# A change to a kernel

A Trainium2 kernel in raw Bass for eight cores. Each change is traced through the code before it is run; then its result is given, and at the end why.

## The inputs

From the reference program:

~~~python
D_MODEL = 2048
BATCH = 2
SEQ = 8192
DEPTH = 1
D_MIX = D_MODEL
HEAD_DIM = 128
D_A = D_MIX // 2
D_B = D_MIX - D_A
N_HEADS_A = D_A // HEAD_DIM
CHUNK = 128
CONV_W = 3
D_FF = 5632
D_IN = 2 * D_A + 3 * D_B
LN_EPS = 1e-5
ALPHA = float((2 * DEPTH) ** 0.25)
BETA = float((8 * DEPTH) ** -0.25)
def setup_inputs(seed: int = 0) -> dict:
    key = jax.random.key(seed)
    ks = jax.random.split(key, 24)
    f32 = jnp.float32
    n = lambda k, shape, s: jax.random.normal(k, shape, f32) * s
    L = DEPTH
    return {
        "x": jax.random.normal(ks[0], (BATCH, SEQ, D_MODEL), f32),
        "ffa_gate": n(ks[1], (L, D_MODEL, D_FF), D_MODEL ** -0.5),
        "ffa_up": n(ks[2], (L, D_MODEL, D_FF), D_MODEL ** -0.5),
        "ffa_down": n(ks[3], (L, D_FF, D_MODEL), BETA * D_FF ** -0.5),
        "ln_a_g": 1.0 + n(ks[4], (L, D_MODEL), 0.01),
        "ln_a_b": n(ks[5], (L, D_MODEL), 0.01),
        "w_in": n(ks[6], (L, D_MODEL, D_IN), D_MODEL ** -0.5),
        "b_in": n(ks[7], (L, D_IN), 0.01),
        "w_s": n(ks[8], (L, N_HEADS_A, CHUNK, CHUNK), 0.5 * CHUNK ** -0.5),
        "b_s": 1.0 + n(ks[9], (L, N_HEADS_A, CHUNK), 0.01),
        "ln_v_g": 1.0 + n(ks[10], (L, D_A), 0.01),
        "ln_v_b": n(ks[11], (L, D_A), 0.01),
        "conv_w": n(ks[12], (L, CONV_W, D_B), CONV_W ** -0.5),
        "w_out": n(ks[13], (L, D_MIX, D_MODEL), BETA * D_MIX ** -0.5),
        "b_out": n(ks[14], (L, D_MODEL), 0.01),
        "ln_m_g": 1.0 + n(ks[15], (L, D_MODEL), 0.01),
        "ln_m_b": n(ks[16], (L, D_MODEL), 0.01),
        "ffc_gate": n(ks[17], (L, D_MODEL, D_FF), D_MODEL ** -0.5),
        "ffc_up": n(ks[18], (L, D_MODEL, D_FF), D_MODEL ** -0.5),
        "ffc_down": n(ks[19], (L, D_FF, D_MODEL), BETA * D_FF ** -0.5),
        "ln_c_g": 1.0 + n(ks[20], (L, D_MODEL), 0.01),
        "ln_c_b": n(ks[21], (L, D_MODEL), 0.01),
    }
~~~

## The kernel

This version passes the check below. Parts that the changes do not touch are left out, as marked.

~~~python
import numpy as np
import concourse.bass as bass
import concourse.mybir as mybir
from concourse.bass_utils import run_bass_kernel_spmd
F32 = mybir.dt.float32
BF16 = mybir.dt.bfloat16
AF = mybir.ActivationFunctionType
ALU = mybir.AluOpType
ALPHA = float(2.0 ** 0.25)
LN_EPS = 1e-5
D, F, SEQ, BATCH, NCORES = 2048, 5632, 8192, 2, 8
DA = D // 2
DB = D - DA
NH = DA // 128
NG = DB // 128
DIN = 2 * DA + 3 * DB
KD = D // 128
NTOK = BATCH * SEQ // NCORES
NP = 2
TP = NTOK // NP
HALO = 2
C0 = 8
W = C0 + TP
TWO = ((C0, 512), (C0 + 512, 512))
THREE = tuple((C0 - HALO + 342 * i, 342) for i in range(3))
assert 3 * 342 == TP + HALO
GROUPS = (2, 3, 3, 3)
FIRST = (0, 2, 5, 8)
LASTG = len(GROUPS) - 1
RING = 49152
NSEM = 6
LAG = 2
NPAIR = KD // 2
LNAT = (3, 4, 6, 7, 9, 10, 12, 13)
SKEW = (("g", 0, 0), ("u", 0, 0), ("g", 1, 0), ("g", 0, 1), ("u", 0, 1), ("g", 1, 1), ("u", 1, 0), ("u", 1, 1))
OCG = ((0, 1, 2, 3), (1, 2, 3, 0))
COLS = {}
NCC = 0
for _nm, _n in (("lnag", KD), ("lnmg", KD), ("lnab", KD), ("lnmb", KD), ("lncg", KD), ("lncb", KD), ("bout", KD),
                ("bu", NH), ("bB", NG), ("bC", NG), ("bX", NG), ("cw", 3 * NG), ("gv", NH), ("bv", NH), ("hm", 1)):
    COLS[_nm] = NCC
    NCC += _n
HID = 12 * W * 2
WORK = HID + 4 * 3 * 342 * 4
Y0, U0 = 0, 8 * TP * 2
VG0 = U0 + 4 * 512 * 4
NB0 = VG0 + 4 * 512 * 4
H0 = 16 * TP * 2
assert NB0 + 4 * 512 * 2 <= WORK and H0 + 2 * W * 4 <= WORK and 2 * 4096 >= 2 * TP * 4
def subs(P, w):
    return THREE if (P, w) == (0, "a") else TWO
class Prog:
    def __init__(self, seen):
        self.seen = seen
        self.table, self.count, self.owner = {}, {}, {}
        nc = self.nc = bass.Bass("TRN2", target_bir_lowering=False)
        dt = lambda n, s: nc.dram_tensor(n, s, F32, kind="ExternalInput")
# ... lines 58 to 67 left out
        self.outT = nc.dram_tensor("outT", [D, NTOK], F32, kind="ExternalOutput")
        sb = nc.alloc_sbuf_tensor
        self.res = sb("res", [128, KD, W], F32)
        self.act = sb("act", [128, KD, W], BF16)
        self.work = sb("work", [128, WORK // 2], BF16)
        self.ring = sb("ring", [128, RING // 2], BF16)
        self.rbsq = sb("rbsq", [128, 2, 4, 512], BF16)
        self.rs = sb("rs", [128, 512], F32)
        self.cpp = sb("cppsb", [128, NCC], F32)
        self.cpa = sb("cpasb", [128, 4 * KD], F32)
        self.k2 = sb("k2", [128, NH, 128], F32)
        self.wT = sb("wTbf", [128, NH * 128], BF16)
        self.vrow = sb("vrow", [128, DA], BF16)
        self.ones_m = sb("ones_m", [128, 128], BF16)
        self.ones_1 = sb("ones_1", [128, 128], BF16)
        self.st = sb("vstat", [128, 16, 6], F32)
        self.sm = sb("vsmall", [128, 8, 16], F32)
        self.carry = sb("carry", [128, NG, 2], F32)
        self.ps = [nc.alloc_psum_tensor(f"ps{i}", [128, 512], F32) for i in range(8)]
        flat = self.res[:].rearrange("p k n -> p (k n)")
        self.wst = flat[:, 0:NH * 128]
        self.ones_f = flat[:, 1024:1152]
        self.brow = [flat[0:1, 2048 + 1024 * i:3072 + 1024 * i] for i in range(3)]
        self.bmid = flat[0:1, 6144:6656].bitcast(BF16)
        self.blow = flat[0:1, 6656:7168].bitcast(BF16)
        sem = nc.alloc_semaphore
        self.s_acc = sem("acc_done")
        self.s_act = sem("act_done")
        self.s_dve = sem("dve_done")
        self.s_mask = sem("mask_done")
        self.s_sum = sem("pair_sums_done")
        self.s_pan = [sem(f"panel{i}_loaded") for i in range(NSEM)]
        self.s_x = {(P, si): sem(f"x{P}{si}_act_loaded") for P in range(NP) for si in range(len(subs(P, "a")))}
        self.s_xres = {(P, si): sem(f"x{P}{si}_res_loaded") for P in range(NP) for si in range(len(subs(P, "a")))}
        self.s_out = {(P, s): sem(f"out{P}{s}_stored") for P in range(NP) for s in range(2)}
        self.s_cpp = sem("cols_loaded")
        self.s_bvin = sem("bvin_loaded")
        self.s_bs = sem("bs_loaded")
        self.s_ws = sem("ws_loaded")
        self.s_vrow = sem("vrow_placed")
        self.panels = []
        self.panel_no = {}
        self.lay_panels()
        self.nbank = 0
        self.nstat = 0
        self.freed = {}
        self.bank_of = {}
        self.slot_of = {}
        self.pend = []
        self.ngroup = 0
    def mark(self, sem, *names):
        n = self.count[sem] = self.count.get(sem, 0) + 1
        for nm in names:
            assert self.owner.setdefault(nm, sem) == sem, nm
            self.table[nm] = n
        return 1
    def at(self, *name):
        return self.seen[name] if self.seen else 1
    def hid(self, k, c, n):
        return self.work[:, k * W + c:k * W + c + n]
    def wf(self, off, n):
        return self.work[:, off // 2:off // 2 + 2 * n].bitcast(F32)
    def sg(self, si, mm, n):
        return self.wf(HID + 4 * n * (4 * si + mm), n)
    def y(self, slot, c, n):
        o = Y0 // 2 + slot * TP + c - C0
        return self.work[:, o:o + n]
    def u(self, hh):
        return self.wf(U0 + 2048 * hh, 512)
    def vg(self, tc):
        return self.wf(VG0 + 2048 * tc, 512)
    def nb(self, tc):
        return self.work[:, NB0 // 2 + 512 * tc:NB0 // 2 + 512 * (tc + 1)]
    def hrow(self, g):
        return self.wf(H0 + 4 * W * (g % 2), W)
    def conv(self, g):
        flat = self.rbsq[:].rearrange("p s c n -> p (s c n)")
        return flat[:, 2 * TP * (g % 2):2 * TP * (g % 2 + 1)].bitcast(F32)
    def col(self, name, i=0):
        o = COLS[name] + i
        return self.cpp[:, o:o + 1]
# ... lines 149 to 155 left out
        before = [i for i, p in enumerate(self.panels) if p["last"] and p["lo"] < hi and lo < p["hi"]]
# ... lines 157 to 164 left out
        for P in range(NP):
# ... lines 166 to 182 left out
                    self.add_panel((P, "X", half), win[:, b + 2 * DB:b + 2 * DB + 256], KD, 256)
                    self.add_panel((P, "B", half), win[:, b:b + 256], KD, 256)
                for key, cg in ((0, 0), (1, 1), (2, 2), (3, 3), (4, 0)):
                    self.add_panel((P, "O", key), wo[:, cg * 512:(cg + 1) * 512], KD, 512)
    def x_cols(self, P, c, n):
        o = HALO + P * TP + c - C0
        return self.xT.ap()[:, o:o + n].rearrange("(k p) n -> p k n", p=128)
    def sp(self):
        sp = self.nc.sync
        sp.dma_start(out=self.cpp[:], in_=self.cpp_d.ap()).then_inc(self.s_cpp, 16)
        sp.dma_start(out=self.brow[0], in_=self.bvin_d.ap()).then_inc(self.s_bvin, 16)
        sp.dma_start(out=self.wst, in_=self.wsT_d.ap()).then_inc(self.s_ws, 16)
        sp.dma_start(out=self.k2[:].rearrange("p h t -> p (h t)"), in_=self.bs_d.ap().partition_broadcast(128)).then_inc(self.s_bs, 16)
        sp.wait_ge(self.s_dve, self.at("bias_low"))
        sp.dma_start(out=self.vrow[1:2, :], in_=self.bmid).then_inc(self.s_vrow, 16)
        sp.dma_start(out=self.vrow[2:3, :], in_=self.blow).then_inc(self.s_vrow, 16)
        sp.wait_ge(self.s_vrow, 32)
        sp.wait_ge(self.s_dve, self.at("wT"))
        sp.wait_ge(self.s_acc, self.at("rw", 1))
        for si, (c, n) in enumerate(THREE):
            sp.dma_start(out=self.res[:, :, c:c + n], in_=self.x_cols(0, c, n)).then_inc(self.s_xres[0, si], 16)
        for P in range(NP):
            for s, (c, n) in enumerate(TWO):
                for q in range(4):
                    sp.wait_ge(self.s_act, self.at("ln_out", P, "c", s, 4 * q + 3))
                    o = P * TP + c - C0
                    dst = self.outT.ap()[512 * q:512 * (q + 1), o:o + n].rearrange("(k p) n -> p k n", p=128)
                    sp.dma_start(out=dst, in_=self.res[:, 4 * q:4 * q + 4, c:c + n]).then_inc(self.s_out[P, s], 16)
                if P + 1 < NP:
                    sp.wait_ge(self.s_out[P, s], 64)
                    sp.dma_start(out=self.res[:, :, c:c + n], in_=self.x_cols(P + 1, c, n)).then_inc(self.s_xres[P + 1, s], 16)
        for s in range(2):
            sp.wait_ge(self.s_out[NP - 1, s], 64)
    def pool_x(self, P, si):
        c, n = subs(P, "a")[si]
        self.nc.gpsimd.dma_start(out=self.act[:, :, c:c + n], in_=self.x_cols(P, c, n)).then_inc(self.s_x[P, si], 16)
    def pool(self):
        pool = self.nc.gpsimd
        self.pool_x(0, 0)
        for n, p in enumerate(self.panels):
            self.pool_sums(max([self.at("panel_used", i) for i in p["before"]], default=0))
            for i in p["before"]:
                pool.wait_ge(self.s_acc, self.at("panel_used", i))
            pool.dma_start(out=p["view"], in_=p["src"].rearrange("(k p) n -> p k n", p=128)).then_inc(self.s_pan[n % NSEM], 16)
            if n == 1:
                self.pool_x(0, 1)
                self.pool_x(0, 2)
                pool.wait_ge(self.s_ws, 16)
                for h in range(NH):
                    v = self.wst[:, h * 128:(h + 1) * 128]
                    pool.affine_select(out=v, in_=v, pattern=[[1, 128]], compare_op=ALU.is_ge, fill=0.0, base=0,
                                       channel_multiplier=-1).then_inc(self.s_mask, 1)
            if p["key"][1:] == ("c", "d", LASTG, 3) and p["key"][0] + 1 < NP:
                P = p["key"][0] + 1
                pool.wait_ge(self.s_acc, self.at("up", P - 1, "c", 10, 1, 3))
                self.pool_x(P, 0)
                self.pool_x(P, 1)
        self.pool_sums(None)
    def pool_sums(self, used):
        while self.sums:
            P, w, si, q = self.sums[0]
            if used is not None and self.at(*self.made(P, w, si, 2 * q + 1)[0]) > used:
                return
            self.sums.pop(0)
            self.pool_sum(P, w, si, q)
    def made(self, P, w, si, pos):
        if w == "m":
            cc = self.out_order(si)[pos][1]
            return ("out_ps", P, si, cc), ("w_out", P, si, cc), cc
        return ("down_ps", P, w, LASTG, si, pos), ("down", P, w, LASTG, si, pos), pos
    def pool_sum(self, P, w, si, q):
        pool = self.nc.gpsimd
        c, n = subs(P, w)[si]
        ca = self.made(P, w, si, 2 * q)[2]
        slot = (self.sum_no[P, w, si, q]) % 2
        before = self.slot_before[P, w, si, q]
        if before:
            pool.wait_ge(self.s_acc, self.at("sumsq", *before))
        pool.wait_ge(self.s_dve, self.at(*self.made(P, w, si, 2 * q + 1)[1]))
        pool.tensor_tensor(out=self.rbsq[:, slot, 2, 0:n], in0=self.res[:, ca, c:c + n], in1=self.res[:, ca + 1, c:c + n],
                           op=ALU.add).then_inc(self.s_sum, self.mark("sum", ("added", P, w, si, q)))
        pool.wait_ge(self.s_act, self.at("squared", P, w, si, 2 * q + 1))
        pool.tensor_tensor(out=self.rbsq[:, slot, 3, 0:n], in0=self.rbsq[:, slot, 0, 0:n], in1=self.rbsq[:, slot, 1, 0:n],
                           op=ALU.add).then_inc(self.s_sum, self.mark("sum", ("squares_added", P, w, si, q)))
    def take_bank(self, name, sem, *evicted):
        b = self.nbank % 4
        self.nbank += 1
        before = self.freed.get(b)
        self.freed[b] = (sem,) + evicted
        self.bank_of[name] = b
        return self.ps[b], before
    def pe_panel(self, key, first):
        n = self.panel_no[key]
        if first:
            self.nc.tensor.wait_ge(self.s_pan[n % NSEM], 16 * (n // NSEM + 1))
        return n, self.panels[n]["view"]
    def pe(self):
        pe = self.nc.tensor
        pe.wait_ge(self.s_dve, self.at("ones"))
        for P in range(NP):
            self.pe_ffn(P, "a")
            self.pe_mixer(P)
            self.pe_ffn(P, "c")
        self.pe_stat(0)
    def pe_stat(self, keep=LAG):
        pe = self.nc.tensor
        while self.pend and self.pend[0][-1] + keep <= self.ngroup:
# ... lines 290 to 301 left out
            pe.matmul(self.ps[b][:, 0:n], self.ones_m[:], self.rbsq[:, slot, 2, 0:n], start=(q == 0),
                      stop=(q == NPAIR - 1)).then_inc(self.s_acc, self.mark("acc", ("sum", P, w, si, q)))
            pe.wait_ge(self.s_sum, self.at("squares_added", P, w, si, q))
            pe.matmul(self.ps[b + 1][:, 0:n], self.ones_m[:], self.rbsq[:, slot, 3, 0:n], start=(q == 0),
                      stop=(q == NPAIR - 1)).then_inc(self.s_acc, self.mark("acc", ("sumsq", P, w, si, q)))
    def pe_gate_up(self, P, w, kind, j, si):
        pe = self.nc.tensor
        c, n = subs(P, w)[si]
        pn, view = self.pe_panel((P, w, kind, j), si == 0)
        for mm in range(4):
# ... lines 312 to 322 left out
            for k in range(KD):
                if fresh and w == "c":
                    pe.wait_ge(self.s_act, self.at("ln_out", P, "m", si, k))
                i = pe.matmul(ps[:, 0:n], view[:, k, mm * 128:(mm + 1) * 128], self.act[:, k, c:c + n],
                              start=(k == 0), stop=(k == KD - 1))
            i.then_inc(self.s_acc, self.mark("acc", name, ("panel_used", pn)))
            self.pe_stat(0)
    def pe_down(self, P, w, g, cg, si):
# ... lines 331 to 334 left out
        for c4 in range(4):
# ... lines 336 to 340 left out
            for k in range(kk):
                if cc == 0:
                    pe.wait_ge(self.s_dve, self.at("hid", P, w, FIRST[g] + k // 4, si, k % 4))
                i = pe.matmul(ps[:, 0:n], view[:, k, c4 * 128:(c4 + 1) * 128], self.hid(k, c, n), start=(k == 0), stop=(k == kk - 1))
            i.then_inc(self.s_acc, self.mark("acc", name, ("panel_used", pn)))
            self.ngroup += 1
            self.pe_stat()
# ... lines 348 to 375 left out
    def pe_rowsums(self):
        pe = self.nc.tensor
        pe.wait_ge(self.s_mask, NH)
        for i in range(2):
            pe.matmul(self.ps[4 + i][:, 0:512], self.ones_f, self.wst[:, i * 512:(i + 1) * 512], start=True,
                      stop=True).then_inc(self.s_acc, self.mark("acc", ("rw", i)))
            self.freed[4 + i] = (self.s_dve, "k2", 4 * i + 3)
    def pe_mix(self, P, p, s):
        pe = self.nc.tensor
        pe.wait_ge(self.s_dve, self.at("v_norm", P, p, s, 3))
        for hh in range(4):
            h = 4 * p + hh
            pe.wait_ge(self.freed[4 + hh][0], self.at(*self.freed[4 + hh][1:]))
            for tc in range(4):
                i = pe.matmul(self.ps[4 + hh][:, tc * 128:(tc + 1) * 128], self.nb(tc)[:, hh * 128:(hh + 1) * 128],
                              self.wT[:, h * 128:(h + 1) * 128], start=True, stop=True)
            i.then_inc(self.s_acc, self.mark("acc", ("mix", P, p, s, hh)))
            self.freed[4 + hh] = (self.s_dve, "y_mix", P, p, s, hh)
    def pe_mixer(self, P):
        pe = self.nc.tensor
        last = None
        for p, s in ((0, 0), (0, 1), (1, 0), (1, 1)):
            c, n = TWO[s]
            pn, view = self.pe_panel((P, "U", p), s == 0)
            for hh in range(4):
# ... lines 401 to 404 left out
                for k in range(KD):
                    if p == 0 and hh == 0:
                        pe.wait_ge(self.s_act, self.at("ln_out", P, "a", s + 1 if P == 0 else s, k))
                    i = pe.matmul(ps[:, 0:n], view[:, k, hh * 128:(hh + 1) * 128], self.act[:, k, c:c + n],
                                  start=(k == 0), stop=(k == KD - 1))
                i.then_inc(self.s_acc, self.mark("acc", name, ("panel_used", pn)))
                self.pe_stat(0)
                if hh == 1 and last:
# ... lines 413 to 416 left out
            for tc in range(4):
# ... lines 418 to 429 left out
                pe.matmul(ps[:, 0:512], self.ones_1[:], self.vrow[:, p * 512:(p + 1) * 512], start=False,
                          stop=True).then_inc(self.s_acc, self.mark("acc", ("v_ps", P, p, s, tc), ("panel_used", pn)))
            last = (p, s)
        for half in range(4):
            for jq in range(2):
                g = 2 * half + jq
                for kind in ("C", "X"):
                    pn, view = self.pe_panel((P, kind, half), jq == 0)
                    for si, (c, n) in enumerate(subs(P, "a")):
# ... lines 439 to 445 left out
                        for k in range(KD):
                            i = pe.matmul(ps[:, 0:n], view[:, k, jq * 128:(jq + 1) * 128], self.act[:, k, c:c + n],
                                          start=(k == 0), stop=(k == KD - 1))
                        i.then_inc(self.s_acc, self.mark("acc", name, ("panel_used", pn)))
                    if last:
                        self.pe_mix(P, *last)
                        last = None
            for jq in range(2):
                g = 2 * half + jq
                pn, view = self.pe_panel((P, "B", half), jq == 0)
                for s, (c, n) in enumerate(TWO):
# ... lines 457 to 460 left out
                    for k in range(KD):
                        i = pe.matmul(ps[:, 0:n], view[:, k, jq * 128:(jq + 1) * 128], self.act[:, k, c:c + n],
                                      start=(k == 0), stop=(k == KD - 1))
                    i.then_inc(self.s_acc, self.mark("acc", name, ("panel_used", pn)))
        for s in range(2):
            for pos, cc in self.out_order(s):
                self.pe_out(P, s, pos, cc)
    def out_order(self, s):
        return [(4 * i + c4, 4 * cg + c4) for i, cg in enumerate(OCG[s]) for c4 in range(4)]
    def pe_out(self, P, s, pos, cc):
        pe = self.nc.tensor
        c, n = TWO[s]
        c4 = cc % 4
        key = 4 if s == 1 and cc < 4 else cc // 4
        pn, view = self.pe_panel((P, "O", key), c4 == 0 and (s == 0 or key == 4))
        name = ("out_ps", P, s, cc)
        ps, before = self.take_bank(name, self.s_dve, "w_out", P, s, cc)
        if before:
            pe.wait_ge(before[0], self.at(*before[1:]))
        for k in range(KD):
            if pos == 0 and k < 8:
                pe.wait_ge(self.s_dve, self.at("y_a", P, k // 4, s, k % 4))
            elif pos == 0:
                pe.wait_ge(self.s_dve, self.at("y_b", P, k - 8, s))
            i = pe.matmul(ps[:, 0:n], view[:, k, c4 * 128:(c4 + 1) * 128], self.y(k, c, n), start=(k == 0), stop=(k == KD - 1))
        i.then_inc(self.s_acc, self.mark("acc", name, ("panel_used", pn)))
        self.ngroup += 1
        self.pe_stat()
        if pos % 2:
            self.pend.append((P, "m", s, n, pos // 2, self.ngroup))
    def amark(self, *name):
        return self.mark("act", name)
    def act_(self):
        act = self.nc.scalar
        act.wait_ge(self.s_dve, self.at("cols"))
        for P in range(NP):
            self.act_ffn(P, "a", (P - 1, "c", 1) if P else None)
            self.act_mixer(P, (P, "a", len(subs(P, "a")) - 1))
            self.act_ffn(P, "c", (P, "m", 1))
        self.act_ln_head(NP - 1, "c", 1)
        for q in range(KD // 2):
            self.act_ln(NP - 1, "c", 1, q)
    def act_stat(self, P, w, si, pos, cc, *made):
        act = self.nc.scalar
        c, n = subs(P, w)[si]
        slot = self.slot_of[P, w, si, pos // 2]
        act.wait_ge(self.s_dve, self.at(*made))
        before = self.slot_before[P, w, si, pos // 2]
        if before:
            act.wait_ge(self.s_sum, self.at("squares_added", *before))
        act.activation(out=self.rbsq[:, slot, pos % 2, 0:n], in_=self.res[:, cc, c:c + n], func=AF.Square).then_inc(
            self.s_act, self.amark("squared", P, w, si, pos))
    def act_ln_head(self, P, w, si):
        act = self.nc.scalar
        c, n = subs(P, w)[si]
        b = self.bank_of["stat", P, w, si]
        act.wait_ge(self.s_acc, self.at("sum", P, w, si, NPAIR - 1))
        if self.ln_before[P, w, si]:
            act.wait_ge(self.s_dve, self.at("ln_rstd", *self.ln_before[P, w, si]))
        act.activation(out=self.rs[:, 0:n], in_=self.ps[b][:, 0:n], func=AF.Square).then_inc(self.s_act, self.amark("ln_msq", P, w, si))
        act.wait_ge(self.s_dve, self.at("ln_var", P, w, si))
        act.activation(out=self.rs[:, 0:n], in_=self.rs[:, 0:n], func=AF.Sqrt).then_inc(self.s_act, self.amark("ln_std", P, w, si))
    def act_ln(self, P, w, si, q):
        act = self.nc.scalar
        c, n = subs(P, w)[si]
        for cc in (2 * q, 2 * q + 1):
            t = self.res[:, cc, c:c + n]
            out = t if w == "c" else self.act[:, cc, c:c + n]
            act.wait_ge(self.s_dve, self.at("ln_t", P, w, si, q))
            act.activation(out=out, in_=t, func=AF.Identity, bias=self.col(f"ln{w}b", cc),
                           scale=self.col(f"ln{w}g", cc)).then_inc(self.s_act, self.amark("ln_out", P, w, si, cc))
    def act_silu(self, P, w, j, si, mm):
        act = self.nc.scalar
        n = subs(P, w)[si][1]
        act.wait_ge(self.s_acc, self.at("gate", P, w, j, si, mm))
        if j:
            act.wait_ge(self.s_dve, self.at("hid", P, w, j - 1, si, mm))
        elif w == "c":
            act.wait_ge(self.s_dve, self.at("y_b", P, NG - 1, 1))
            act.wait_ge(self.s_act, self.at("c_row", P, NG - 1, len(subs(P, "a")) - 1))
        elif P:
            act.wait_ge(self.s_dve, self.at("hid", P - 1, "c", 10, 1, 3))
        act.activation(out=self.sg(si, mm, n), in_=self.ps[self.bank_of["gate", P, w, j, si, mm]][:, 0:n],
                       func=AF.Silu).then_inc(self.s_act, self.amark("silu", P, w, j, si, mm))
    def act_silus(self, P, w, j, si):
        for mm in range(4):
            self.act_silu(P, w, j, si, mm)
    def act_ffn(self, P, w, late):
        ns = len(subs(P, w))
        for g, npair in enumerate(GROUPS):
            for j in range(FIRST[g], FIRST[g] + npair):
                if g == 0 and ns == 2:
                    continue
                for si in range(ns):
                    self.act_silus(P, w, j, si)
            if g == 0 and ns == 2:
                self.act_silu(P, w, 0, 0, 0)
                self.act_ln_head(*late)
                for mm in range(1, 4):
                    self.act_silu(P, w, 0, 0, mm)
                for q in range(KD // 2):
                    self.act_ln(*late, q)
                self.act_silus(P, w, 1, 0)
                self.act_silus(P, w, 0, 1)
                self.act_silus(P, w, 1, 1)
        for si in range(ns):
            for cc in range(KD):
                self.act_stat(P, w, si, cc, cc, "down", P, w, LASTG, si, cc)
                if si:
                    self.act_beside(P, w, si - 1, cc)
    def act_beside(self, P, w, si, pos):
        if pos == 2:
            self.act_ln_head(P, w, si)
        if pos in LNAT:
            q = LNAT.index(pos)
            if q:
                self.act_ln(P, w, si, q - 1)
        if pos == KD - 1:
            self.act_ln(P, w, si, len(LNAT) - 1)
    def act_mixer(self, P, late):
        act = self.nc.scalar
        self.act_ln_head(*late)
        before = None
        for p, s in ((0, 0), (0, 1), (1, 0), (1, 1)):
            for hh in range(4):
                act.wait_ge(self.s_acc, self.at("u_ps", P, p, s, hh))
                if before:
                    act.wait_ge(self.s_dve, self.at("y_a", P, *before, hh))
                act.activation(out=self.u(hh), in_=self.ps[self.bank_of["u_ps", P, p, s, hh]][:, 0:512], func=AF.Gelu_apprx_tanh,
                               bias=self.col("bu", 4 * p + hh)).then_inc(self.s_act, self.amark("u", P, p, s, hh))
            for tc in range(4):
                if before is None:
                    self.act_ln(*late, 2 * tc)
                    self.act_ln(*late, 2 * tc + 1)
                act.wait_ge(self.s_acc, self.at("v_ps", P, p, s, tc))
                if before:
                    act.wait_ge(self.s_dve, self.at("y_a", P, *before, tc))
                act.activation(out=self.vg(tc), in_=self.ps[self.bank_of["v_ps", P, p, s, tc]][:, 0:512],
                               func=AF.Gelu_apprx_tanh).then_inc(self.s_act, self.amark("v", P, p, s, tc))
            act.wait_ge(self.s_dve, self.at("v_var", P, p, s))
            act.activation(out=self.sm[:, 5, :], in_=self.sm[:, 4, :], func=AF.Sqrt).then_inc(self.s_act, self.amark("v_std", P, p, s))
            before = (p, s)
        for g in range(NG):
            for si, (c, n) in enumerate(subs(P, "a")):
                act.wait_ge(self.s_acc, self.at("C", P, g, si))
                if g >= 2:
                    act.wait_ge(self.s_dve, self.at("tap2", P, g - 2))
                else:
                    act.wait_ge(self.s_dve, self.at("y_a", P, 1, 1, 3))
                act.activation(out=self.hrow(g)[:, c:c + n], in_=self.ps[self.bank_of["C", P, g, si]][:, 0:n], func=AF.Identity,
                               bias=self.col("bC", g)).then_inc(self.s_act, self.amark("c_row", P, g, si))
        for s in range(2):
            for pos, cc in self.out_order(s):
                self.act_stat(P, "m", s, pos, cc, "w_out", P, s, cc)
                if s:
                    self.act_beside(P, "m", 0, pos)
    def dmark(self, *name):
        return self.mark("dve", name)
    def dve(self):
        self.dve_setup()
        for P in range(NP):
            self.dve_ffn(P, "a", (P - 1, "c", 1) if P else None)
            self.dve_mixer(P, (P, "a", len(subs(P, "a")) - 1))
            self.dve_ffn(P, "c", (P, "m", 1))
        self.dve_ln_head(NP - 1, "c", 1)
        self.dve_ln_scale(NP - 1, "c", 1)
        for q in range(KD // 2):
            self.dve_ln(NP - 1, "c", 1, q)
    def dve_setup(self):
        dve = self.nc.vector
        dve.memset(self.ones_f, 1.0).then_inc(self.s_dve, self.dmark("ones_f"))
        dve.memset(self.vrow[:], 0.0).then_inc(self.s_dve, self.dmark("vrow0"))
        dve.memset(self.ones_1[:], 1.0).then_inc(self.s_dve, self.dmark("ones_1"))
        dve.memset(self.ones_m[:], 1.0 / D).then_inc(self.s_dve, self.dmark("ones"))
        dve.wait_ge(self.s_cpp, 16)
        dve.tensor_scalar(out=self.cpa[:], in0=self.cpp[:, 0:4 * KD], scalar1=ALPHA, scalar2=None,
                          op0=ALU.mult).then_inc(self.s_dve, self.dmark("scaled"))
        dve.wait_ge(self.s_dve, self.at("scaled"))
        dve.tensor_tensor(out=self.cpa[:, 2 * KD:3 * KD], in0=self.cpa[:, 2 * KD:3 * KD],
                          in1=self.cpp[:, COLS["bout"]:COLS["bout"] + KD], op=ALU.add).then_inc(self.s_dve, self.dmark("cols"))
        b0, b1, b2 = self.brow
        dve.wait_ge(self.s_bvin, 16)
        dve.wait_ge(self.s_dve, self.at("vrow0"))
        dve.tensor_copy(out=self.vrow[0:1, :], in_=b0).then_inc(self.s_dve, self.dmark("bias_hi"))
        dve.wait_ge(self.s_dve, self.at("bias_hi"))
        dve.tensor_tensor(out=b1, in0=b0, in1=self.vrow[0:1, :], op=ALU.subtract).then_inc(self.s_dve, self.dmark("bias_r1"))
        dve.wait_ge(self.s_dve, self.at("bias_r1"))
        dve.tensor_copy(out=self.bmid, in_=b1).then_inc(self.s_dve, self.dmark("bias_mid"))
        dve.wait_ge(self.s_dve, self.at("bias_mid"))
        dve.tensor_tensor(out=b2, in0=b1, in1=self.bmid, op=ALU.subtract).then_inc(self.s_dve, self.dmark("bias_r2"))
        dve.wait_ge(self.s_dve, self.at("bias_r2"))
        dve.tensor_copy(out=self.blow, in_=b2).then_inc(self.s_dve, self.dmark("bias_low"))
        dve.wait_ge(self.s_mask, NH)
        dve.tensor_copy(out=self.wT[:], in_=self.wst).then_inc(self.s_dve, self.dmark("wT"))
    def dve_k2(self):
        dve = self.nc.vector
        dve.wait_ge(self.s_bs, 16)
        for h in range(NH):
            dve.wait_ge(self.s_acc, self.at("rw", h // 4))
            dve.scalar_tensor_tensor(out=self.k2[:, h, :], in0=self.ps[4 + h // 4][:, (h % 4) * 128:(h % 4 + 1) * 128],
                                     scalar=self.col("bv", h), in1=self.k2[:, h, :], op0=ALU.mult,
                                     op1=ALU.add).then_inc(self.s_dve, self.dmark("k2", h))
    def dve_ln_head(self, P, w, si):
        dve = self.nc.vector
        c, n = subs(P, w)[si]
        b = self.bank_of["stat", P, w, si]
        dve.wait_ge(self.s_acc, self.at("sumsq", P, w, si, NPAIR - 1))
        dve.wait_ge(self.s_act, self.at("ln_msq", P, w, si))
        dve.scalar_tensor_tensor(out=self.rs[:, 0:n], in0=self.ps[b + 1][:, 0:n], scalar=LN_EPS, in1=self.rs[:, 0:n], op0=ALU.add,
                                 op1=ALU.subtract).then_inc(self.s_dve, self.dmark("ln_var", P, w, si))
    def dve_ln_scale(self, P, w, si):
        dve = self.nc.vector
        n = subs(P, w)[si][1]
        b = self.bank_of["stat", P, w, si]
        dve.wait_ge(self.s_act, self.at("ln_std", P, w, si))
        dve.wait_ge(self.s_dve, self.at("ln_var", P, w, si))
        dve.reciprocal(out=self.ps[b + 1][:, 0:n], in_=self.rs[:, 0:n]).then_inc(self.s_dve, self.dmark("ln_rstd", P, w, si))
        dve.wait_ge(self.s_dve, self.at("ln_rstd", P, w, si))
    def dve_ln(self, P, w, si, q):
        dve = self.nc.vector
        c, n = subs(P, w)[si]
        b = self.bank_of["stat", P, w, si]
        t = self.res[:, 2 * q:2 * q + 2, c:c + n]
        mean = self.ps[b][:, 0:n].unsqueeze(1).to_broadcast([128, 2, n])
        rstd = self.ps[b + 1][:, 0:n].unsqueeze(1).to_broadcast([128, 2, n])
        dve.wait_ge(self.s_act, self.at("squared", P, w, si, KD - 1))
        dve.wait_ge(self.s_sum, self.at("squares_added", P, w, si, NPAIR - 1))
        dve.tensor_tensor(out=t, in0=t, in1=mean, op=ALU.subtract).then_inc(self.s_dve, self.dmark("ln_cen", P, w, si, q))
        dve.wait_ge(self.s_dve, self.at("ln_cen", P, w, si, q))
        dve.tensor_tensor(out=t, in0=t, in1=rstd, op=ALU.mult).then_inc(self.s_dve, self.dmark("ln_t", P, w, si, q))
    def dve_beside(self, P, w, si, pos):
        if pos == 2:
            self.dve_ln_head(P, w, si)
        if pos == LNAT[0]:
            self.dve_ln_scale(P, w, si)
        if pos in LNAT:
            self.dve_ln(P, w, si, LNAT.index(pos))
    def dve_hid(self, P, w, j, si, mm):
        dve = self.nc.vector
        c, n = subs(P, w)[si]
        g = max(i for i in range(len(GROUPS)) if FIRST[i] <= j)
        k = 4 * (j - FIRST[g]) + mm
        dve.wait_ge(self.s_act, self.at("silu", P, w, j, si, mm))
        dve.wait_ge(self.s_acc, self.at("up", P, w, j, si, mm))
        dve.scalar_tensor_tensor(out=self.hid(k, c, n), in0=self.sg(si, mm, n), scalar=0.5,
                                 in1=self.ps[self.bank_of["up", P, w, j, si, mm]][:, 0:n], op0=ALU.mult,
                                 op1=ALU.mult).then_inc(self.s_dve, self.dmark("hid", P, w, j, si, mm))
    def dve_down(self, P, w, g, si, cc):
        dve = self.nc.vector
        c, n = subs(P, w)[si]
        t = self.res[:, cc, c:c + n]
        ps = self.ps[self.bank_of["down_ps", P, w, g, si, cc]][:, 0:n]
        dve.wait_ge(self.s_acc, self.at("down_ps", P, w, g, si, cc))
        if g:
            dve.wait_ge(self.s_dve, self.at("down", P, w, g - 1, si, cc))
            if w == "c" and g == 1:
                dve.scalar_tensor_tensor(out=t, in0=ps, scalar=self.cpa[:, 3 * KD + cc:3 * KD + cc + 1], in1=t, op0=ALU.add,
                                         op1=ALU.add).then_inc(self.s_dve, self.dmark("down", P, w, g, si, cc))
# ... lines 719 to 724 left out
        else:
            dve.wait_ge(self.s_act, self.at("ln_out", P, "m", si, cc))
            dve.wait_ge(self.s_dve, self.at("ln_t", P, "m", si, cc // 2))
            dve.scalar_tensor_tensor(out=t, in0=t, scalar=self.cpa[:, KD + cc:KD + cc + 1], in1=ps, op0=ALU.mult,
                                     op1=ALU.add).then_inc(self.s_dve, self.dmark("down", P, w, g, si, cc))
    def dve_hids(self, P, w, j, si):
        for mm in range(4):
            self.dve_hid(P, w, j, si, mm)
    def dve_ffn(self, P, w, late):
        ns = len(subs(P, w))
        for g, npair in enumerate(GROUPS):
            for j in range(FIRST[g], FIRST[g] + npair):
                if g == 0 and ns == 2:
                    continue
                for si in range(ns):
                    self.dve_hids(P, w, j, si)
                if (P, w, j) == (0, "a", 0):
                    self.dve_k2()
            if g == 0 and ns == 2:
                self.dve_ln_head(*late)
                self.dve_ln_scale(*late)
                for q in range(2):
                    self.dve_ln(*late, q)
                for mm in range(4):
                    self.dve_ln(*late, 2 + mm)
                    self.dve_hid(P, w, 0, 0, mm)
                for q in range(6, KD // 2):
                    self.dve_ln(*late, q)
                self.dve_hids(P, w, 0, 1)
                self.dve_hids(P, w, 1, 0)
                self.dve_hids(P, w, 1, 1)
            if g != LASTG:
                for cg in range(4):
                    for si in range(ns):
                        for c4 in range(4):
                            self.dve_down(P, w, g, si, 4 * cg + c4)
                continue
            for si in range(ns):
                for cc in range(KD):
                    self.dve_down(P, w, g, si, cc)
                    if si:
                        self.dve_beside(P, w, si - 1, cc)
    def dve_mixer(self, P, late):
# ... lines 768 to 775 left out
        for half in range(4):
            for g in (2 * half, 2 * half + 1):
                self.dve_conv(P, g)
            for g in (2 * half, 2 * half + 1):
                for s, (c, n) in enumerate(TWO):
                    dve.wait_ge(self.s_acc, self.at("B", P, g, s))
                    dve.wait_ge(self.s_dve, self.at("tap2", P, g))
                    dve.scalar_tensor_tensor(out=self.y(8 + g, c, n), in0=self.ps[self.bank_of["B", P, g, s]][:, 0:n],
                                             scalar=self.col("bB", g), in1=self.conv(g)[:, c - C0:c - C0 + n], op0=ALU.add,
                                             op1=ALU.mult).then_inc(self.s_dve, self.dmark("y_b", P, g, s))
                self.dve_residual(P, 2 * g)
                self.dve_residual(P, 2 * g + 1)
# ... lines 788 to 792 left out
    def dve_residual(self, P, cc):
        dve = self.nc.vector
        t = self.res[:, cc, C0:W]
        li = len(subs(P, "a")) - 1
        dve.wait_ge(self.s_act, self.at("ln_out", P, "a", li, cc))
        dve.wait_ge(self.s_dve, self.at("ln_t", P, "a", li, cc // 2))
        dve.tensor_scalar(out=t, in0=t, scalar1=self.cpa[:, cc:cc + 1], scalar2=self.cpa[:, 2 * KD + cc:2 * KD + cc + 1], op0=ALU.mult,
                          op1=ALU.add).then_inc(self.s_dve, self.dmark("residual", P, cc))
    def dve_vnorm(self, P, p, s):
# ... lines 802 to 804 left out
        for tc in range(4):
            dve.wait_ge(self.s_act, self.at("v", P, p, s, tc))
            for hh in range(4):
                dve.bn_stats(out=st[:, 4 * tc + hh, :], in_=self.vg(tc)[:, hh * 128:(hh + 1) * 128]).then_inc(
                    self.s_dve, self.dmark("v_bn", P, p, s, tc, hh))
        dve.wait_ge(self.s_dve, self.at("v_bn", P, p, s, 3, 3))
        dve.tensor_tensor(out=sm[:, 0, :], in0=st[:, :, 1], in1=st[:, :, 4], op=ALU.add).then_inc(self.s_dve, self.dmark("v_sum", *key))
        dve.tensor_tensor(out=sm[:, 1, :], in0=st[:, :, 1], in1=st[:, :, 4], op=ALU.subtract).then_inc(self.s_dve, self.dmark("v_dif", *key))
        dve.tensor_tensor(out=sm[:, 2, :], in0=st[:, :, 2], in1=st[:, :, 5], op=ALU.add).then_inc(self.s_dve, self.dmark("v_sq", *key))
        dve.wait_ge(self.s_dve, self.at("v_dif", *key))
        dve.tensor_tensor(out=sm[:, 3, :], in0=sm[:, 1, :], in1=sm[:, 1, :], op=ALU.mult).then_inc(self.s_dve, self.dmark("v_dif2", *key))
        dve.wait_ge(self.s_dve, self.at("v_sq", *key))
        dve.tensor_scalar(out=sm[:, 2, :], in0=sm[:, 2, :], scalar1=1.0 / 128, scalar2=LN_EPS, op0=ALU.mult,
                          op1=ALU.add).then_inc(self.s_dve, self.dmark("v_within", *key))
        dve.tensor_scalar(out=sm[:, 0, :], in0=sm[:, 0, :], scalar1=0.5, scalar2=None,
                          op0=ALU.mult).then_inc(self.s_dve, self.dmark("v_mean", *key))
        dve.wait_ge(self.s_dve, self.at("v_within", *key))
        dve.scalar_tensor_tensor(out=sm[:, 4, :], in0=sm[:, 3, :], scalar=0.25, in1=sm[:, 2, :], op0=ALU.mult,
                                 op1=ALU.add).then_inc(self.s_dve, self.dmark("v_var", *key))
        dve.wait_ge(self.s_act, self.at("v_std", *key))
        dve.reciprocal(out=sm[:, 6, :], in_=sm[:, 5, :]).then_inc(self.s_dve, self.dmark("v_rstd", *key))
        dve.wait_ge(self.s_dve, self.at("v_rstd", *key))
        for tc in range(4):
            for hh in range(4):
                i = 4 * tc + hh
                hs = slice(hh * 128, (hh + 1) * 128)
                dve.tensor_scalar(out=self.nb(tc)[:, hs], in0=self.vg(tc)[:, hs], scalar1=sm[:, 0, i:i + 1], scalar2=sm[:, 6, i:i + 1],
                                  op0=ALU.subtract, op1=ALU.mult).then_inc(self.s_dve, self.dmark("v_norm", P, p, s, tc))
    def dve_ya(self, P, p, s):
        dve = self.nc.vector
        c, n = TWO[s]
        for hh in range(4):
# ... lines 837 to 839 left out
            m3 = self.ps[4 + hh][:, 0:512].rearrange("p (c t) -> p c t", c=4)
            dve.wait_ge(self.s_acc, self.at("mix", P, p, s, hh))
            if hh == 0:
                dve.wait_ge(self.s_dve, self.at("v_norm", P, p, s, 3))
# ... lines 844 to 846 left out
            dve.wait_ge(self.s_dve, self.at("y_mix", P, p, s, hh))
            dve.wait_ge(self.s_act, self.at("u", P, p, s, hh))
            dve.tensor_tensor(out=self.y(h, c, n), in0=self.vg(hh), in1=self.u(hh), op=ALU.mult).then_inc(
                self.s_dve, self.dmark("y_a", P, p, s, hh))
    def dve_conv(self, P, g):
# ... lines 852 to 854 left out
        if P:
            dve.wait_ge(self.s_dve, self.at("tap2", P, g - 2) if g >= 2 else self.at("y_a", P, 1, 1, 3))
            dve.tensor_copy(out=hr[:, C0 - 2:C0], in_=self.carry[:, g, :]).then_inc(self.s_dve, self.dmark("h_head", P, g))
        for si, (c, n) in enumerate(cs):
            dve.wait_ge(self.s_acc, self.at("X", P, g, si))
            dve.wait_ge(self.s_act, self.at("c_row", P, g, si))
            dve.scalar_tensor_tensor(out=hr[:, c:c + n], in0=self.ps[self.bank_of["X", P, g, si]][:, 0:n], scalar=self.col("bX", g),
                                     in1=hr[:, c:c + n], op0=ALU.add, op1=ALU.mult).then_inc(self.s_dve, self.dmark("h_prod", P, g, si))
        if P == 0:
            dve.wait_ge(self.s_dve, self.at("h_prod", P, g, 0))
            dve.tensor_scalar(out=hr[:, C0 - 2:C0], in0=hr[:, C0 - 2:C0], scalar1=self.col("hm"), scalar2=None,
                              op0=ALU.mult).then_inc(self.s_dve, self.dmark("h_head", P, g))
        dve.wait_ge(self.s_dve, self.at("h_head", P, g))
        dve.wait_ge(self.s_dve, self.at("h_prod", P, g, len(cs) - 1))
        if P == 0:
            dve.tensor_copy(out=self.carry[:, g, :], in_=hr[:, W - 2:W]).then_inc(self.s_dve, self.dmark("carry", g))
        if g >= 2:
            dve.wait_ge(self.s_dve, self.at("y_b", P, g - 2, 1))
        dve.tensor_scalar(out=cv, in0=hr[:, C0 - 2:W - 2], scalar1=self.col("cw", g), scalar2=None,
                          op0=ALU.mult).then_inc(self.s_dve, self.dmark("tap0", P, g))
        dve.wait_ge(self.s_dve, self.at("tap0", P, g))
        dve.scalar_tensor_tensor(out=cv, in0=hr[:, C0 - 1:W - 1], scalar=self.col("cw", NG + g), in1=cv, op0=ALU.mult,
# ... lines 877 to 880 left out
    def dve_out(self, P, s, cc):
        dve = self.nc.vector
        c, n = TWO[s]
        t = self.res[:, cc, c:c + n]
        dve.wait_ge(self.s_acc, self.at("out_ps", P, s, cc))
        dve.wait_ge(self.s_dve, self.at("residual", P, cc))
        dve.tensor_tensor(out=t, in0=self.ps[self.bank_of["out_ps", P, s, cc]][:, 0:n], in1=t,
                          op=ALU.add).then_inc(self.s_dve, self.dmark("w_out", P, s, cc))
    def note_order(self):
        order = [(P, w, si) for P in range(NP) for w in ("a", "m", "c") for si in range(len(subs(P, w)))]
        self.ln_before = dict(zip(order, [None] + order[:-1]))
        seq = [o + (q,) for o in order for q in range(NPAIR)]
        self.slot_before = {q: seq[i - 2] if i >= 2 else None for i, q in enumerate(seq)}
        self.sums = list(seq)
        self.sum_no = {q: i for i, q in enumerate(seq)}
    def write(self):
        self.note_order()
        self.sp()
        self.pool()
        self.pe()
        self.act_()
        self.dve()
        return self
def build():
    counted = Prog(None).write()
    return Prog(counted.table).write().nc
# ... lines 907 to 932 left out
def kernel(**inputs):
    nc = build()
    in_maps = [host_inputs(inputs, core) for core in range(NCORES)]
    res = run_bass_kernel_spmd(nc, in_maps, core_ids=list(range(NCORES)))
    out = np.empty((BATCH * SEQ, D), np.float32)
    for core in range(NCORES):
        out[core * NTOK:(core + 1) * NTOK] = res.results[core]["outT"].T
    return out.reshape(BATCH, SEQ, D)
~~~

## The check

Each version is built for the chip and then run in the instruction-level simulator with its race detector on. The run must end, and the outputs must be finite and agree with the reference within bounds. A version can fail by a data race, a semaphore race, a deadlock, NaN or inf, wrong values, a read of memory that it has not written, or a refusal by the build. The simulator fills memory that was never written with NaN and refuses most reads of bytes that still belong to an earlier tile. The race detector takes semaphore waits and drains, with what follows from them, as order. Queue order serves between TensorE's matmuls and transposes, except in the row-tile case below; on another engine it does not order a compute instruction's write after an earlier compute instruction's read, whatever the distance. It also counts as data races, when nothing orders them, two engines on one PSUM bank and 32-partition quadrant, reads included; two matmuls from different row tiles of one tiling mode into one bank and quadrant; and two Pool instructions in which different Q7 cores both read or both write the same 16 partitions, the cores being counted from each operand's start partition. A wait on an engine's compute instruction covers its earlier compute instructions. Most reads of SBUF or PSUM bytes last written under another tensor's name are refused, padding included.

## Change 1, to the kernel above

~~~diff
--- before.py
+++ after.py
@@ -30,6 +30,7 @@
 RING = 49152
 NSEM = 6
 LAG = 2
+POOLQ = (5, 6, 7)
 NPAIR = KD // 2
 LNAT = (3, 4, 6, 7, 9, 10, 12, 13)
 SKEW = (("g", 0, 0), ("u", 0, 0), ("g", 1, 0), ("g", 0, 1), ("u", 0, 1), ("g", 1, 1), ("u", 1, 0), ("u", 1, 1))
@@ -96,6 +97,9 @@
         self.s_dve = sem("dve_done")
         self.s_mask = sem("mask_done")
         self.s_sum = sem("pair_sums_done")
+        self.s_tail = sem("last_chunks_normalised")
+        stat = self.rbsq[:].rearrange("p s c n -> p (s c n)")
+        self.tail = [stat[:, 1024 * i:1024 * (i + 1)].bitcast(F32) for i in range(2)]
         self.s_pan = [sem(f"panel{i}_loaded") for i in range(NSEM)]
         self.s_x = {(P, si): sem(f"x{P}{si}_act_loaded") for P in range(NP) for si in range(len(subs(P, "a")))}
         self.s_xres = {(P, si): sem(f"x{P}{si}_res_loaded") for P in range(NP) for si in range(len(subs(P, "a")))}
@@ -204,6 +208,7 @@
         for P in range(NP):
             for s, (c, n) in enumerate(TWO):
                 for q in range(4):
+                    sp.wait_ge(self.s_act, self.at("ln_out", P, "c", s, 4 * q + 1))
                     sp.wait_ge(self.s_act, self.at("ln_out", P, "c", s, 4 * q + 3))
                     o = P * TP + c - C0
                     dst = self.outT.ap()[512 * q:512 * (q + 1), o:o + n].rearrange("(k p) n -> p k n", p=128)
@@ -238,6 +243,19 @@
                 self.pool_x(P, 0)
                 self.pool_x(P, 1)
         self.pool_sums(None)
+        self.pool_tail()
+    def pool_tail(self):
+        pool = self.nc.gpsimd
+        c, n = TWO[1]
+        pool.wait_ge(self.s_act, self.at("tail_scale"))
+        for q in POOLQ:
+            for cc in (2 * q, 2 * q + 1):
+                t = self.res[:, cc, c:c + n]
+                pool.tensor_tensor(out=t, in0=t, in1=self.tail[0], op=ALU.subtract).then_inc(
+                    self.s_tail, self.mark("tail", ("tail_cen", cc)))
+                pool.wait_ge(self.s_tail, self.at("tail_cen", cc))
+                pool.tensor_tensor(out=t, in0=t, in1=self.tail[1], op=ALU.mult).then_inc(
+                    self.s_tail, self.mark("tail", ("tail_t", cc)))
     def pool_sums(self, used):
         while self.sums:
             P, w, si, q = self.sums[0]
@@ -497,9 +515,22 @@
             self.act_ffn(P, "a", (P - 1, "c", 1) if P else None)
             self.act_mixer(P, (P, "a", len(subs(P, "a")) - 1))
             self.act_ffn(P, "c", (P, "m", 1))
-        self.act_ln_head(NP - 1, "c", 1)
-        for q in range(KD // 2):
-            self.act_ln(NP - 1, "c", 1, q)
+        self.act_tail()
+    def act_tail(self):
+        act = self.nc.scalar
+        P, w, si = NP - 1, "c", 1
+        b = self.bank_of["stat", P, w, si]
+        act.wait_ge(self.s_acc, self.at("sumsq", P, w, si, NPAIR - 1))
+        self.act_ln_head(P, w, si)
+        act.activation(out=self.tail[0], in_=self.ps[b][:, 0:512], func=AF.Copy).then_inc(self.s_act, self.amark("tail_mean"))
+        act.wait_ge(self.s_dve, self.at("ln_rstd", P, w, si))
+        act.activation(out=self.tail[1], in_=self.ps[b + 1][:, 0:512], func=AF.Copy).then_inc(self.s_act, self.amark("tail_scale"))
+        own = [q for q in range(KD // 2) if q not in POOLQ]
+        for i, q in enumerate(own):
+            self.act_ln(P, w, si, q)
+            if i < len(POOLQ) and i >= 1:
+                self.act_ln(P, w, si, POOLQ[i - 1])
+        self.act_ln(P, w, si, POOLQ[-1])
     def act_stat(self, P, w, si, pos, cc, *made):
         act = self.nc.scalar
         c, n = subs(P, w)[si]
@@ -526,7 +557,10 @@
         for cc in (2 * q, 2 * q + 1):
             t = self.res[:, cc, c:c + n]
             out = t if w == "c" else self.act[:, cc, c:c + n]
-            act.wait_ge(self.s_dve, self.at("ln_t", P, w, si, q))
+            if (P, w, si) == (NP - 1, "c", 1) and q in POOLQ:
+                act.wait_ge(self.s_tail, self.at("tail_t", cc))
+            else:
+                act.wait_ge(self.s_dve, self.at("ln_t", P, w, si, q))
             act.activation(out=out, in_=t, func=AF.Identity, bias=self.col(f"ln{w}b", cc),
                            scale=self.col(f"ln{w}g", cc)).then_inc(self.s_act, self.amark("ln_out", P, w, si, cc))
     def act_silu(self, P, w, j, si, mm):
@@ -624,7 +658,7 @@
             self.dve_ffn(P, "c", (P, "m", 1))
         self.dve_ln_head(NP - 1, "c", 1)
         self.dve_ln_scale(NP - 1, "c", 1)
-        for q in range(KD // 2):
+        for q in range(KD // 2 - len(POOLQ)):
             self.dve_ln(NP - 1, "c", 1, q)
     def dve_setup(self):
         dve = self.nc.vector
@@ -685,8 +719,13 @@
         rstd = self.ps[b + 1][:, 0:n].unsqueeze(1).to_broadcast([128, 2, n])
         dve.wait_ge(self.s_act, self.at("squared", P, w, si, KD - 1))
         dve.wait_ge(self.s_sum, self.at("squares_added", P, w, si, NPAIR - 1))
+        tail = (P, w, si) == (NP - 1, "c", 1)
+        if tail:
+            dve.wait_ge(self.s_act, self.at("tail_mean"))
         dve.tensor_tensor(out=t, in0=t, in1=mean, op=ALU.subtract).then_inc(self.s_dve, self.dmark("ln_cen", P, w, si, q))
         dve.wait_ge(self.s_dve, self.at("ln_cen", P, w, si, q))
+        if tail:
+            dve.wait_ge(self.s_act, self.at("tail_scale"))
         dve.tensor_tensor(out=t, in0=t, in1=rstd, op=ALU.mult).then_inc(self.s_dve, self.dmark("ln_t", P, w, si, q))
     def dve_beside(self, P, w, si, pos):
         if pos == 2:
~~~

### Trace

1. The diff in order.
 - `POOLQ = (5, 6, 7)`: a constant naming pairs.
 - `__init__`: new semaphore `s_tail`, and `self.tail[0..1]`, float32 views of `rbsq`.
 - `sp`: an added wait on `ln_out` for chunk 4q+1 before each store.
 - `pool_tail`: after `pool_sums(None)`, Pool subtracts and multiplies on `res` chunks 10 to 15, columns 520 to 1031, counting on `s_tail`.
 - `act_tail`: replaces the last `act_ln_head` and `act_ln` loop; two Copy activations from `ps[b]` and `ps[b+1]` into `tail`; new pair order.
 - `act_ln`: last LN waits on `s_tail` for pairs 5 to 7.
 - `dve`: the last loop covers pairs 0 to 4.
 - `dve_ln`: for (1,"c",1), waits on `tail_mean` and `tail_scale`.

2. The views. `rbsq` is [128, 2, 4, 512] bf16, 4096 elements per partition, 2048 per slot. `stat[:, 0:1024]` is slot 0, rows 0 and 1 (the squares); `stat[:, 1024:2048]` is slot 0, rows 2 and 3 (the sums). Each bitcasts to 512 float32, matching n = 512. No SBUF is added, and the tensor name stays `rbsq`.

3. Is slot 0 still in use when ACT writes the tail? There are 13 normalisations (3+2+2 and 2+2+2) times 8 pairs, 104 entries. Entry 102 (pair 6 of the last) has slot 0 and entry 103 has slot 1. Readers of slot 0 are Pool's additions and PE's `sum`/`sumsq` matmuls. `act.wait_ge(self.s_acc, self.at("sumsq", P, w, si, NPAIR - 1))` names entry 103, PE's last, so all PE reads are covered. PE waited on `squares_added` for 103, which covers Pool's earlier reads and writes. ACT's own squares of pair 6 were waited on by Pool before its addition, so the chain returns to ACT. The convolution's use of the same bytes lies before these squares. Slot 0 is free.

4. PSUM banks on the last normalisation. ACT reads `ps[b]` for `ln_msq`; DVE waits for it, reads `ps[b+1]` for `ln_var`; ACT takes the square root in `rs`, then Copy reads `ps[b]`. At that time DVE may run the reciprocal, writing `ps[b+1]`: the other bank. DVE's first centring reads `ps[b]` only after `wait_ge(self.s_act, self.at("tail_mean"))`. ACT's second Copy reads `ps[b+1]` after `ln_rstd`, so after the reciprocal's write. It may run beside DVE's centring on `ps[b]`, again different banks. DVE's multiply by `rstd`, reading `ps[b+1]`, waits on `tail_scale`. The PSUM rule of the Trainium skill, that two engines on one bank and quadrant collide even on reads, is met by these waits, on `tail_mean`, `ln_rstd` and `tail_scale`. Later DVE centrings and multiplies meet no ACT PSUM access, since `act_ln` reads `res`. PE has finished its writes. The choice of `b` lies in left-out lines of `pe_stat`, but only the pair b, b+1 is used here.

5. Can these waits form a cycle? ACT's `tail_mean` needs `ln_var`, which DVE issues in `dve_ln_head` before any `dve_ln`. `tail_scale` needs `ln_rstd`, issued in `dve_ln_scale`, also before the first `dve_ln`. Pool reaches `pool_tail` only after all its sums, which need `down` and `squared`, both earlier in their queues. ACT waits for `sumsq` of 103, which needs Pool's last sum, and that is before `pool_tail`. No instruction waits on a later one of its own queue.

6. Counts on `s_tail`: chunk 10 gives centring 1 and product 2, chunk 11 gives 3 and 4, and chunk 12 gives 5 and 6; chunk 15 ends at 11 and 12. Only Pool increments it, and nothing clears it. Names are tuples in both passes: `amark("tail_mean")` stores `("tail_mean",)`, and `at("tail_mean")` looks up the same. `ln_out`, `squared` and the rest keep `s_act` as owner.

7. Pool on `res`. Who touched chunks 10 to 15 before? DVE's last `down` writes, which Pool waited for in `pool_sum`; ACT's square reads, before `tail_scale` on ACT's count; Pool's own `added` reads. Queue order alone does not order that last write-after-read, but `added` goes to PE's `sum` wait, then `sumsq`, then ACT, then `tail_scale`, on which Pool waits. So it is ordered. Within a chunk, the product waits on `tail_cen` of that chunk; different chunks are disjoint. Every operand starts at partition 0 with 128 partitions, so each Q7 core stays on its own 16. The operands are SBUF float32 on Pool, which the skill permits (no PSUM operand).

8. Division between engines: DVE takes `range(8 - 3)`, pairs 0 to 4, chunks 0 to 9; Pool takes chunks 10 to 15. No pair is missed or normalised twice. `tail[1]` holds the reciprocal of the standard deviation, read after `ln_rstd`, so Pool's arithmetic equals DVE's: (t − mean) × rstd.

9. ACT's order. `own` is [0,1,2,3,4]. i=0 does pair 0; i=1 pair 1, then `POOLQ[0]`=5; i=2 pair 2, then `POOLQ[1]`=6; i=3 pair 3; i=4 pair 4; afterwards `POOLQ[-1]`=7. The order 0,1,5,2,6,3,4,7 holds each pair once. Pair 5 waits on `tail_t` 10 and 11 separately, counts 2 and 4. Its in-place write follows Pool's last access.

10. Does the new order break the stores? SP group 0 holds chunks 0–3 (pairs 0,1): waits on 1 and 3. Group 1 holds pairs 2 and 3: 5 and 7. Group 2 holds chunks 8–11, pairs 4 and 5: pair 5 precedes pair 4 on ACT, so the old wait on chunk 11 would not cover chunk 9; the added `4 * q + 1` wait names chunk 9. Group 3 waits on 13 and 15, pairs 6 and 7. Each names the odd, later chunk of its pair, so the even one is covered. For the other normalisations the added wait is already implied.

11. The moved code drops no wait: `act_ln_head` is called inside `act_tail` with its own waits, and `dve_ln` retains `squared` and `squares_added`. The `(NP - 1, "c", 1)` tests hit only this normalisation, because `late` in `dve_ffn` for P=1,"a" is (0,"c",1) and `dve_beside` uses si 0. The Copy activation from PSUM to float32 SBUF is an ordinary read. No uninitialised bytes are read: both views are written in full before `tail_scale`.

12. Weighing: no fault is found. The riskiest new accesses are ACT's two Copies beside DVE on the statistic banks, closed by `tail_mean`, `ln_rstd` and `tail_scale`; next is the out-of-order store of group 2, closed by the added `4 * q + 1` wait. The forecast is that this version passes.

Verdict before the run: it passes the check (chance of passing: 92 in 100).

### Result

The version passed the check. It also gave the right result on a Trainium2 chip.

## Why change 1 passed

A near version failed with a data race:

~~~text
RaceCondition: Single-core race (core 0)
READ(res) without proper synchronization with prior op WRITE(res) which is Activation instruction #949, but this READ is only synchronized with Activation instructions through #948. The current op is SDMA packets on HWDGE queue of SP (qSPDynamicHW) engines 0,1,2,3,4,5,6,7,8,9,10,11,12,13,14,15 (#25 on engine 0).
Prior Instruction I-29516 : ACT Activation out=[dt.float32@res_set+8776:[[16512, 128], [1, 512]]] in=[dt.float32@res_set+8776:[[16512, 128], [1, 512]], dt.float32@cppsb_set+88:[[185, 128], [1, 1]], dt.float32@cppsb_set+72:[[185, 128], [1, 1]], 0] func=ActivationFunctionType.Identity  update:S[act_done]++1
[cut]
~~~

From that version to this one:

~~~diff
--- before.py
+++ after.py
@@ -209,4 +209,5 @@
             for s, (c, n) in enumerate(TWO):
                 for q in range(4):
+                    sp.wait_ge(self.s_act, self.at("ln_out", P, "c", s, 4 * q + 1))
                     sp.wait_ge(self.s_act, self.at("ln_out", P, "c", s, 4 * q + 3))
                     o = P * TP + c - C0
~~~

The place most easily broken is the store of output rows in group q = 2, chunks 8 to 11. `act_tail` issues pairs in the order 0, 1, 5, 2, 6, 3, 4, 7, so chunks 10 and 11 are normalised before chunks 8 and 9. The old wait on `ln_out` for `4 * q + 3` = 11 is therefore already met when chunk 7 is waited for, and says nothing of chunks 8 and 9. The added `self.at("ln_out", P, "c", s, 4 * q + 1)` names chunk 9, and a wait on an engine's compute instruction covers its earlier compute instructions, so chunk 8 is covered too.

The near version lacks just this line. Its message blames the SP DMA's read of `res` against ACT's write at `res_set+8776`. With W = 1032, 8776 = 8 × 1032 + 520: chunk 8 of the second half. The operands `cppsb_set+88` and `+72` are `lncb` and `lncg` plus 8, the same chunk. The read was ordered only through #948, which fits chunk 7, waited on for group 1; chunk 8 follows as #949.

The rule is the checker's: semaphore waits make order. It rests on the stated check and the message.

The Copies on the statistic banks are kept apart by `tail_mean`, `ln_rstd` and `tail_scale`; removing one of those is not run.

The trace in hindsight. Step 10 decided it: pair 5 runs before pair 4 on ACT, so the wait on chunk 11 misses chunk 9, and the added line names it. The near version's message confirms that step at chunk 8. 

Step 4 rested on left-out lines of `pe_stat` for the choice of b, as it said. Step 3 counted 13 normalisations and 104 pairs, which recounts correctly, but took the slot from `sum_no`; where `slot_of` is filled is not printed.

The pass settles the doubts about the tail views in slot 0, the bank pairs and the Pool chunks for the detector, and the chip also gave the right result.

To carry over. When a change reorders the instructions of one engine, check each wait that named the last of a group: it covers only what is issued earlier in the new order, so name the instruction that is now last as well.
